# A change to a kernel

A Trainium2 kernel in raw Bass. Each change is traced through the code before it is run; then its result is given, and at the end why.

## The inputs

From the reference program:

~~~python
D_MODEL = 1024
BATCH = 1
SEQ = 512
DEPTH = 2
ALPHA = (2 * DEPTH) ** 0.25
BETA = (8 * DEPTH) ** -0.25
LN_EPS = 1e-5
A_HEADS = 8
A_HEAD_DIM = 64
IDX_HEADS = 8
IDX_DIM = 64
TOPK_MAX = 256
Q_BLOCK = 128
G_HEADS = 4
G_DK = 128
G_DV = 128
G_RANK = 16
G_TAU = 16.0
G_CHUNK = 64
M_INNER = 2 * D_MODEL
M_HEADS = 4
M_DH = M_INNER // M_HEADS
M_CONV = 4
M_QKV_BLOCK = 4
M_CHUNK = 64
D_FF = 4 * D_MODEL
A_WIDTH = A_HEADS * A_HEAD_DIM
G_WIDTH = G_HEADS * G_DV
EVEN_SPLITS = (A_HEADS * A_HEAD_DIM, A_HEAD_DIM, A_HEAD_DIM,
               IDX_HEADS * IDX_DIM, IDX_DIM, IDX_HEADS,
               G_HEADS * G_DK, G_HEADS * G_DK, G_HEADS * G_DV, G_HEADS * G_DV, G_RANK)
EVEN_COLS = sum(EVEN_SPLITS)
kernel_name = "hybrid_dsa_gla_mlstm_deepnorm"
_drawn_inputs = setup_inputs
def setup_inputs(seed: int = 0) -> dict:
    key = jax.random.key(seed)
    ks = iter(jax.random.split(key, 32))
    def nrm(shape, scale):
        return jax.random.normal(next(ks), shape, jnp.float32) * scale
    NE = (DEPTH + 1) // 2
    NO = DEPTH // 2
    nblk = M_INNER // M_QKV_BLOCK
    f_bias = jnp.linspace(3.0, 6.0, M_HEADS, dtype=jnp.float32)[None, :] + nrm((NO, M_HEADS), 0.01)
    i_bias = nrm((NO, M_HEADS), 0.1)
    return {
        "x": nrm((BATCH, SEQ, D_MODEL), 1.0),
        "ev_w_in": nrm((NE, D_MODEL, EVEN_COLS), D_MODEL ** -0.5),
        "ev_g_w2": nrm((NE, G_RANK, G_HEADS * G_DK), G_RANK ** -0.5),
        "ev_g_b2": nrm((NE, G_HEADS * G_DK), 0.1),
        "ev_g_norm": 1.0 + nrm((NE, G_HEADS, G_DV), 0.02),
        "ev_w_out": nrm((NE, A_WIDTH + G_WIDTH, D_MODEL), (A_WIDTH + G_WIDTH) ** -0.5 * BETA),
        "od_w_in": nrm((NO, D_MODEL, 2 * M_INNER), D_MODEL ** -0.5),
        "od_conv_w": nrm((NO, M_CONV, M_INNER), M_CONV ** -0.5),
        "od_conv_b": nrm((NO, M_INNER), 0.02),
        "od_w_q": nrm((NO, nblk, M_QKV_BLOCK, M_QKV_BLOCK), M_QKV_BLOCK ** -0.5),
        "od_w_k": nrm((NO, nblk, M_QKV_BLOCK, M_QKV_BLOCK), M_QKV_BLOCK ** -0.5),
        "od_w_v": nrm((NO, nblk, M_QKV_BLOCK, M_QKV_BLOCK), M_QKV_BLOCK ** -0.5),
        "od_w_gate": nrm((NO, 3 * M_INNER, 2 * M_HEADS), (3 * M_INNER) ** -0.5),
        "od_b_gate": jnp.concatenate([i_bias, f_bias], axis=-1),
        "od_skip": 1.0 + nrm((NO, M_INNER), 0.02),
        "od_norm": 1.0 + nrm((NO, M_HEADS, M_DH), 0.02),
        "od_w_out": nrm((NO, M_INNER, D_MODEL), M_INNER ** -0.5 * BETA),
        "ln1_g": 1.0 + nrm((DEPTH, D_MODEL), 0.02),
        "ln1_b": nrm((DEPTH, D_MODEL), 0.02),
        "ln2_g": 1.0 + nrm((DEPTH, D_MODEL), 0.02),
        "ln2_b": nrm((DEPTH, D_MODEL), 0.02),
        "mlp_w1": nrm((DEPTH, D_MODEL, D_FF), D_MODEL ** -0.5),
        "mlp_w2": nrm((DEPTH, D_FF, D_MODEL), D_FF ** -0.5 * BETA),
    }
def setup_inputs(seed=0):
    import zlib
    import numpy as np
    out = dict(_drawn_inputs(seed))
    spreads = {}
    factors = {'ev_g_w2': 3.042,
     'ev_g_b2': 7.019,
     'ev_g_norm': 8.0,
     'od_conv_b': 4.598,
     'od_skip': 8.0,
     'od_norm': 8.0}
    for name, (base, spread) in spreads.items():
        noise = np.random.default_rng([zlib.crc32(name.encode()), seed]).standard_normal(out[name].shape)
        drawn = base * np.exp(spread * noise) if base else spread * noise
        out[name] = __import__('jax').numpy.asarray(drawn.astype(out[name].dtype))
    for name, factor in factors.items():
        out[name] = (out[name] * factor).astype(out[name].dtype)
    return out
~~~

## The kernel

This version passes the check below. Parts that the changes do not touch are left out, as marked.

~~~python
from contextlib import ExitStack
import concourse.bass as bass
from concourse import mybir
F32 = mybir.dt.float32
F32R = mybir.dt.float32r
U32 = mybir.dt.uint32
ALU = mybir.AluOpType
ACT = mybir.ActivationFunctionType
AX = mybir.AxisListType
P = 128
SLOTS = 8
WIDE = 512
# ... lines 13 to 15 left out
A_HEADS, A_DIM, TOPK = 8, 64, 128
G_HEADS, G_DIM, G_RANK, G_TAU = 4, 128, 16, 16.0
M_HEADS, M_CONV, M_BLK = 4, 4, 4
def hybrid_trunk(nc, x, ev_w_in, ev_g_w2, ev_g_b2, ev_g_norm, ev_w_out, od_w_in, od_conv_w, od_conv_b,
                 od_w_q, od_w_k, od_w_v, od_w_gate, od_b_gate, od_skip, od_norm, od_w_out,
                 ln1_g, ln1_b, ln2_g, ln2_b, mlp_w1, mlp_w2, out):
    _, S, D = x.shape
    T = S // P
    KD = D // P
    DEPTH = ln1_g.shape[0]
    ALPHA = (2 * DEPTH) ** 0.25
    FF = mlp_w1.shape[2]
    CH = FF // WIDE
    INNER = od_w_out.shape[1]
    DH = INNER // M_HEADS
    CT = DH // P
# ... lines 32 to 46 left out
    LAPS = [column_lap(w_in, IQ, 512), small_lap, column_lap(w_in, AQ, 512), column_lap(w_in, GQ, 512),
            column_lap(w_in, GK, 512), column_lap(w_in, GV, 512), column_lap(w_in, GR, 512),
            column_lap(ev_w_out[0], 0, WIDE), column_lap(ev_w_out[0], WIDE, WIDE)]
    L_IQ, L_SMALL, L_AQ, L_GQ, L_GK, L_GV, L_GR, L_WO = range(8)
    WIDTHS = {L_SMALL: 232}
    def add_mlp(layer):
        base = len(LAPS)
# ... lines 54 to 59 left out
    L_MLP0 = add_mlp(0)
    L_XM = len(LAPS)
    for h in range(M_HEADS):
        LAPS.append(column_lap(od_w_in[0], h * WIDE, WIDE))
    L_GATE, L_PROJ = {}, {}
# ... lines 65 to 71 left out
    L_MLP1 = add_mlp(1)
    N_LAPS = len(LAPS)
    top = ExitStack()
    def sem(name):
        return top.enter_context(nc.semaphore(name))
    def sbuf(scope, name, shape, dt=F32):
        return scope.enter_context(nc.sbuf_tensor(name, shape, dt))
    with top:
        resid = sbuf(top, "resid", [P, T, D])
        xT_hi = sbuf(top, "xT_hi", [P, KD, S], F32R)
        xT_lo = sbuf(top, "xT_lo", [P, KD, S], F32R)
        w_raw = sbuf(top, "w_raw", [P, SLOTS, WIDE])
        w_hi = sbuf(top, "w_hi", [P, SLOTS, WIDE], F32R)
        w_lo = sbuf(top, "w_lo", [P, SLOTS, WIDE], F32R)
        ident = sbuf(top, "ident", [P, P])
        eps = sbuf(top, "eps", [P, 1])
        ones = sbuf(top, "ones", [P, P])
        ps = top.enter_context(nc.psum_tensor("ps", [P, 8, WIDE], F32))
        w_landed = [sem(f"w_landed{k}") for k in range(SLOTS)]
        w_rounded = sem("w_rounded")
        w_split = sem("w_split")
        w_used = sem("w_used")
        xp_done = sem("xp_done")
        xp_hi = sem("xp_hi")
        xp_lo = sem("xp_lo")
        added = sem("added")
        consts = sem("consts")
        dve_step = sem("dve_step")
        act_step = sem("act_step")
        pool_step = sem("pool_step")
        n_step = {"dve": 0, "act": 0, "pool": 0}
        n_added = [0]
        n_xp = [0]
        def stepper(eng, name, semaphore):
            def step(ins):
                n_step[name] += 1
                ins.then_inc(semaphore, 1)
                eng.wait_ge(semaphore, n_step[name])
            return step
        def load_tile(sp, lap, k, parts):
            if not (isinstance(lap, int) and lap == 0):
# ... lines 113 to 121 stand in the diff
            return (lap + 1 + (len(small_lap(0)) - 1 if before else 0)) * 16
        def round_tile(act, lap, k, width=WIDE):
            act.wait_ge(w_landed[k], landed(lap))
            if not (isinstance(lap, int) and lap == 0):
                act.wait_ge(w_used, lap * SLOTS + k - SLOTS + 1)
            act.activation(w_hi[:, k, 0:width], w_raw[:, k, 0:width], ACT.Copy).then_inc(w_rounded, 1)
        def split_tile(dve, lap, k, width=WIDE):
# ... lines 129 to 137 stand in the diff
                for k in ks:
                    split_tile(dve, lap, k, WIDTHS.get(lap, WIDE) if isinstance(lap, int) else WIDE)
        def tile_T(pe, k, a_hi, a_lo, outs, first, last):
            for dst, c0, cn in outs:
                pe.matmul(dst, w_hi[:, k, c0:c0 + cn], a_hi, start=first, stop=False)
                pe.matmul(dst, w_hi[:, k, c0:c0 + cn], a_lo, start=False, stop=False)
                mm = pe.matmul(dst, w_lo[:, k, c0:c0 + cn], a_hi, start=False, stop=last)
            mm.then_inc(w_used, 1)
        def tile_N(pe, k, a_hi, a_lo, bank0, first, last):
            for t in range(T):
                ts = slice(t * P, (t + 1) * P)
                pe.matmul(ps[:, bank0 + t, :], a_hi[:, ts], w_hi[:, k, :], start=first, stop=False)
                pe.matmul(ps[:, bank0 + t, :], a_hi[:, ts], w_lo[:, k, :], start=False, stop=False)
                mm = pe.matmul(ps[:, bank0 + t, :], a_lo[:, ts], w_hi[:, k, :], start=False, stop=last)
# ... lines 152 to 156 left out
        def lap_N(pe, lap, bank0):
            for k in range(SLOTS):
                pe.wait_ge(w_split, lap * SLOTS + k + 1)
                tile_N(pe, k, xT_hi[:, k, :], xT_lo[:, k, :], bank0, k == 0, k == SLOTS - 1)
        def lap_rows(pe, lap, a_hi, a_lo, bank_left, bank_right, before_left, before_right):
            for half, bank0, before in ((0, bank_left, before_left), (1, bank_right, before_right)):
                before()
# ... lines 164 to 169 stand in the diff
            return (lap + 1) * SLOTS
        def add_half(dve, half, bank0):
            for t in range(T):
                r = resid[:, t, half * WIDE:(half + 1) * WIDE]
                dve.tensor_tensor(r, ps[:, bank0 + t, :], r, ALU.add).then_inc(added, 1)
        def transpose_pe(pe, src, t):
# ... lines 176 to 196 stand in the diff
        g_w2_all = sbuf(even, "g_w2", [64 + G_RANK, WIDE])
        g_w2 = g_w2_all[64:64 + G_RANK, :]
        g_b2 = sbuf(even, "g_b2", [65, WIDE])[64:65, :]
        x_landed, params = sem("x_landed"), sem("params")
        with nc.Block() as block:
            @block.sync
            def _(sp):
                for t in range(T):
                    sp.dma_start(resid[:, t, :], x[0, t * P:(t + 1) * P, :]).then_inc(x_landed, 16)
                load_lap(sp, 0)
                load_lap(sp, 1)
# ... lines 208 to 231 left out
            def _(pe):
                pe.wait_ge(consts, 1)
                pe.wait_ge(x_landed, 16 * T)
                for t in range(T):
                    transpose_pe(pe, resid, t)
            @block.scalar
            def _(act):
                act.dma_start(g_w2, ev_g_w2[0]).then_inc(params, 16)
                act.dma_start(g_b2, ev_g_b2[0:1, :]).then_inc(params, 16)
                for t in range(T):
                    transpose_act(act, 0, t)
                    act.mul(resid[:, t, :], resid[:, t, :], ALPHA)
                round_lap(act, 0)
            @block.vector
            def _(dve):
                for t in range(T):
                    transpose_dve(dve, 0, t)
                split_lap(dve, 0)
        n_xp[0] = 8
        gla_in = ExitStack()
# ... lines 252 to 280 left out
            def _(sp):
                for lap in range(L_IQ + 2, L_GR + 3):
                    load_lap(sp, lap)
# ... lines 284 to 389 left out
            def _(pool):
                step = stepper(pool, "pool", pool_step)
                def causal(ap, fill):
                    return pool.affine_select(out=ap, in_=ap, compare_op=ALU.is_ge, fill=fill, base=0,
                                              pattern=[[-1, P]], channel_multiplier=1)
                step(pool.memset(key_mask[:, 0, 0:P], 0.0))
                causal(key_mask[:, 0, 0:P], MASKED).then_inc(mask_ready, 1)
                for b in range(1, T):
                    pool.wait_ge(score_added, b * A_HEADS)
                    causal(score[:, b - 1, b * P:(b + 1) * P], NEG).then_inc(causal_done, 1)
                for b in range(1, T):
                    pool.wait_ge(chosen, b)
                    causal(key_mask[:, b, b * P:(b + 1) * P], MASKED).then_inc(mask_ready, 1)
# ... lines 403 to 520 left out
        with nc.Block() as block:
            @block.sync
            def _(sp):
                sp.dma_start(g_norm[:], ev_g_norm[0:1].rearrange("o h d -> o (h d)").broadcast_to([P, WIDE])
                             ).then_inc(g_norm_landed, 16)
# ... lines 526 to 638 left out
            def _(dve):
# ... lines 640 to 689 left out
                for c in range(T):
# ... lines 691 to 695 left out
                    for h in range(G_HEADS):
                        ins = dve.bn_aggr(g_mv[:, h, :], g_stat[:, h, :])
# ... lines 698 to 701 left out
                    for h in range(G_HEADS):
                        hs = slice(h * P, (h + 1) * P)
                        ins = dve.tensor_scalar(diff[:, 0, hs], ps[:, 4 + c, hs], g_mv[:, h, 0:1],
                                                g_std[:, c % 2, h:h + 1], ALU.subtract, ALU.mult)
                    step(ins)
                    dve.wait_ge(sg_ready, c + 1)
# ... lines 708 to 731 stand in the diff
                    transpose_dve(dve, base, t)
# ... lines 733 to 821 stand in the diff
            h_lo = sbuf(own, f"h_lo{m}", [P, 2, 4, S], F32R)
            HB = m * CH * 4
            AB = n_added[0]
            up = lambda c: L0 + 2 * c - 1
            down = lambda c: L0 + 2 * c + 2
            last = CH - 1
            DOWN_LAST = L0 + 2 * CH - 1
            assert CH % 2 == 0
# ... lines 830 to 842 stand in the diff
                        for k in range(SLOTS):
                            pe.wait_ge(w_split, lap * SLOTS + k + 1)
                            tile_T(pe, k, xT_hi[:, k, :], xT_lo[:, k, :], full_banks(bank0), k == 0, k == SLOTS - 1)
                    def down_chunk(c, lap, par, bank_left, left_free, right_free):
                        pe.wait_ge(h_ready, HB + c * 4 + 4)
                        lap_rows(pe, lap, lambda kk: h_hi[:, par, kk, :], lambda kk: h_lo[:, par, kk, :],
                                 bank_left, 4 - bank_left, left_free, right_free)
                    def both(c, par, first=False):
# ... lines 851 to 853 left out
                        down_chunk(c, down(c), par, 4 * par,
                                   (lambda: None) if first else (lambda: pe.wait_ge(added, AB + c * 8)),
                                   lambda: pe.wait_ge(h_relu, HB + c * 4 + 8))
                    pe.wait_ge(xp_lo, n_xp[0])
                    up_chunk(0, L0, 0)
                    both(0, 0, first=True)
# ... lines 860 to 867 stand in the diff
                        act.wait_ge(w_used, lap * SLOTS + SLOTS)
                        act.wait_ge(h_ready, HB + c * 4) if not isinstance(c, int) or HB + c else None
                        for j in range(4):
                            act.activation(r_buf[:, j, :], ps[:, bank0 + j, :], ACT.Relu).then_inc(h_relu, 1)
                        if deep:
                            act.wait_ge(w_used, (lap - 1) * SLOTS)
                        for j in range(4):
                            act.wait_ge(h_relu, HB + c * 4 + j + 1)
                            act.activation(h_hi[:, par, j, :], r_buf[:, j, :], ACT.Square).then_inc(h_rounded, 1)
                    def both(c, par):
# ... lines 878 to 890 stand in the diff
                        for j in range(4):
                            dve.wait_ge(h_rounded, HB + c * 4 + j + 1)
                            dve.tensor_tensor(r_buf[:, j, :], r_buf[:, j, :], r_buf[:, j, :], ALU.mult).then_inc(h_sq, 1)
                        for j in range(4):
                            dve.wait_ge(h_sq, HB + c * 4 + j + 1)
                            dve.tensor_tensor(h_lo[:, par, j, :], r_buf[:, j, :], h_hi[:, par, j, :].bitcast(F32),
                                              ALU.subtract).then_inc(h_ready, 1)
                    def add_down(half, lap, bank0):
                        dve.wait_ge(w_used, lap * SLOTS + 4 + 4 * half)
                        add_half(dve, half, bank0)
                    def both(c, par):
                        split_lap(dve, down(c))
                        rest(c + 1, 1 - par)
                        split_lap(dve, up(c + 2), range(4))
# ... lines 905 to 926 stand in the diff
        val = sbuf(odd, "val", [P, T, INNER])
        qk_blk = sbuf(odd, "qk_blk", [P, NC, M_BLK])
        bd_mask = sbuf(odd, "bd_mask", [P, P // M_BLK, M_BLK])
# ... lines 930 to 951 left out
        PAD = M_CONV - 1
        N_PARAMS = 28
        with nc.Block() as block:
            @block.sync
            def _(sp):
# ... lines 957 to 970 left out
                for d in range(M_BLK):
                    for i in range(3):
                        param(g_rows[d:P:M_BLK, i, :, :], od_w_gate[0, i * INNER:(i + 1) * INNER].rearrange(
# ... lines 974 to 979 stand in the diff
            def _(pool):
                step = stepper(pool, "pool", pool_step)
                pool.memset(xm[:, :, :, 0:PAD], 0.0).then_inc(od_zero, 1)
# ... lines 983 to 996 left out
            def _(pe):
# ... lines 998 to 1025 left out
                pe.wait_ge(xm_out, CT * M_HEADS)
                from_group(M_HEADS - 1)
            @block.scalar
            def _(act):
# ... lines 1030 to 1035 stand in the diff
                    if g == 0:
                        act.wait_ge(od_zero, 2)
                        act.wait_ge(od_params, 16 * N_PARAMS)
# ... lines 1039 to 1043 left out
                    for j in range(CT):
# ... lines 1045 to 1047 left out
                        act.activation(conv[:, ct % 2, :], ps[:, j, :], ACT.Identity, bias=conv_b[:, ct:ct + 1],
                                       scale=conv_w[:, PAD, ct:ct + 1]).then_inc(conv0, 1)
# ... lines 1050 to 1055 left out
            def _(dve):
# ... lines 1057 to 1063 left out
                for i in range(3):
# ... lines 1065 to 1067 left out
                    if i == 1:
                        step(dve.tensor_tensor(g_fold[:, 0, :, :], g_fold[:, 0, :, :], g_fold[:, 1, :, :], ALU.add))
                dve.tensor_copy(g_mat[:, :, :, 0:4], g_fold[:, :, :, 0:4]).then_inc(fold_done, 1)
                dve.tensor_copy(g_mat[:, :, :, 32:36], g_fold[:, :, :, 4:8]).then_inc(fold_done, 1)
                def values_out(g):
# ... lines 1073 to 1078 stand in the diff
                        ct = g * CT + j
                        dve.wait_ge(conv0, ct + 1)
                        for tap in range(PAD):
                            ins = dve.scalar_tensor_tensor(out=conv[:, ct % 2, :], in0=xm[:, g % 2, j, tap:tap + S],
# ... lines 1083 to 1098 left out
        b_row = sbuf(rows, "b_row", [4, S])
# ... lines 1100 to 1105 left out
        sig_ready = sem("sig_ready")
        with nc.Block() as block:
            @block.sync
            def _(sp):
                load_lap(sp, L_GATE[0] + 2)
            @block.gpsimd
            def _(pool):
                step = stepper(pool, "pool", pool_step)
                pool.memset(one_row[:], 1.0).then_inc(row_const, 1)
                step(pool.memset(above[:], 0.0))
                step(pool.affine_select(out=above[:], in_=above[:], compare_op=ALU.is_ge, fill=MASKED, base=0,
                                        pattern=[[1, P]], channel_multiplier=-1))
            @block.scalar
            def _(act):
                step = stepper(act, "act", act_step)
                act.activation(i_row[:], gate_x[0:4, :], ACT.Identity, bias=gate_b[0:4, :])
                step(act.activation(f_rows[32:36, 0, :], gate_x[32:36, :], ACT.Identity, bias=gate_b[32:36, :]))
                step(act.activation(f_rows[32:36, 1, :], f_rows[32:36, 0, :], ACT.Abs))
                step(act.activation(f_rows[32:36, 1, :], f_rows[32:36, 1, :], ACT.Exp, scale=-1.0))
                act.activation(f_rows[32:36, 1, :], f_rows[32:36, 1, :], ACT.Ln, bias=1.0).then_inc(f_ready, 1)
                act.wait_ge(m_done, 1)
                act.activation(m_row[:], m_row[:], ACT.Exp, scale=-1.0).then_inc(em_ready, 1)
                round_lap(act, L_GATE[0] + 1)
                act.wait_ge(w_used, lap_done(L_GATE[0]))
                for t in range(T):
                    act.activation(hg[:, t, :], ps[:, 4 + t, :], ACT.Sigmoid).then_inc(sig_ready, 1)
# ... lines 1132 to 1148 left out
            def _(pe):
                lap_N(pe, L_GATE[0], 4)
                pe.wait_ge(a_ready, 1)
                for t in range(T):
                    pe.transpose(ps[:, 0, t * 4:t * 4 + 4], a_row[:, t * P:(t + 1) * P], ident[0:4, 0:4])
                pe.wait_ge(em_ready, 1)
                for t in range(T):
                    mm = pe.transpose(ps[:, 0, (T + t) * 4:(T + t) * 4 + 4], m_row[:, t * P:(t + 1) * P],
                                      ident[0:4, 0:4])
                mm.then_inc(cols_done, 1)
        rows.close()
        heads = ExitStack()
# ... lines 1161 to 1168 left out
        y_hi = sbuf(heads, "y_hi", [P, CT, S], F32R)
        y_lo = sbuf(heads, "y_lo", [P, CT, S], F32R)
# ... lines 1171 to 1173 left out
        den_mm, den_ready, num_mm, h_gated, h_var, h_stdr, h_normed = (
            sem("den_mm"), sem("den_ready"), sem("num_mm"), sem("h_gated"), sem("h_var"), sem("h_stdr"),
            sem("h_normed"))
        hT_mm, xs_ready, y_f32, y_rounded, y_ready = (sem("hT_mm"), sem("xs_ready"), sem("y_f32"), sem("y_rounded"),
                                                      sem("y_ready"))
        AB = n_added[0]
# ... lines 1180 to 1190 stand in the diff
                    for j in range(CT):
                        if h >= 1:
                            pool.wait_ge(z_mm, CT * (h - 1) + j + 1)
                        pool.tensor_tensor(
# ... lines 1195 to 1200 stand in the diff
                    pe.matmul(ps[:, far(h) + 3, :], ident[0:M_HEADS, h:h + 1].broadcast_to([M_HEADS, P]), neg_M[:], start=True, stop=True).then_inc(m_bc, 1)
                    for j in range(CT):
                        pe.wait_ge(bdqk_ready, h * CT + j + 1)
# ... lines 1204 to 1207 left out
                def dots(h):
                    pe.wait_ge(z_out, CT * (h + 1))
                    for i in range(T):
                        n = (T - i) * P
                        for j in range(CT):
                            mm = pe.matmul(ps[:, far(h) + i, 0:n], xcT[:, h * CT + j, i * P:(i + 1) * P],
# ... lines 1214 to 1217 left out
                def numerators(h):
# ... lines 1219 to 1223 left out
                    for t in range(T):
                        for i in range(t + 1):
                            mm = pe.matmul(ps[:, near(h) + t, :], lhs(i, t), val[:, i, h * DH:(h + 1) * DH],
                                           start=(i == 0), stop=(i == t))
                        mm.then_inc(num_mm, 1)
                def turn(h):
                    pe.wait_ge(h_normed, T * (h + 1))
                    for j in range(CT):
                        if h < LAST:
                            pe.wait_ge(z_out, CT * (h + 1) + j + 1)
                        for t in range(T):
                            mm = pe.transpose(ps[:, near(h) + j, t * P:(t + 1) * P], hg[:, t, j * P:(j + 1) * P],
                                              ident[:])
# ... lines 1237 to 1248 stand in the diff
                            pe.wait_ge(w_split, L_PROJ[h] * SLOTS + half * 4 + kk + 1)
                            tile_N(pe, half * 4 + kk, y_hi[:, kk, :], y_lo[:, kk, :], bank0, kk == 0, kk == 3)
                start(0)
                dots(0)
                for h in range(M_HEADS):
                    numerators(h)
                    if h < LAST:
                        pe.wait_ge(den_ready, h + 1)
                        lap_N(pe, L_GATE[h + 1], far(h))
# ... lines 1258 to 1268 stand in the diff
                    act.wait_ge(m_bc, h + 1)
                    act.activation(neg_all[:], ps[:, far(h) + 3, :], ACT.Copy).then_inc(m_bc_out, 1)
                    for j in range(CT):
                        act.wait_ge(z_mm, CT * h + j + 1)
                        act.activation(zT[:, j, :], ps[:, far(h) + j, :], ACT.Copy).then_inc(z_out, 1)
                def exponentials(h):
                    for i in range(T):
                        act.wait_ge(diag_ready, T * h + i + 1)
                        bias = a_col[:, 0, i, h:h + 1]
                        if i < T - 1:
                            act.activation(wts[:, OFF[i] + P:OFF[i] + (T - i) * P], neg_all[:, (i + 1) * P:], ACT.Exp,
                                           bias=bias)
# ... lines 1281 to 1283 left out
                for h in range(M_HEADS):
# ... lines 1285 to 1293 left out
                    for j in range(CT):
                        act.wait_ge(y_f32, CT * h + j + 1)
                        act.activation(y_hi[:, j, :], hg[:, j, :], ACT.Copy).then_inc(y_rounded, 1)
                    if h < LAST:
                        act.wait_ge(y_ready, CT * (h + 1))
                        act.wait_ge(w_used, lap_done(L_GATE[h + 1]))
# ... lines 1300 to 1306 stand in the diff
                def diagonals(h):
                    dve.wait_ge(m_bc_out, h + 1)
                    for i in range(T):
                        dve.tensor_tensor(wts[:, OFF[i]:OFF[i] + P], neg_all[:, i * P:(i + 1) * P], above[:],
                                          ALU.add).then_inc(diag_ready, 1)
# ... lines 1312 to 1321 left out
                for h in range(M_HEADS):
# ... lines 1323 to 1350 left out
                    for j in range(CT):
                        ct = h * CT + j
                        dve.scalar_tensor_tensor(out=hg[:, j, :], in0=ps[:, near(h) + j, :], scalar=norm_c[:, ct:ct + 1],
                                                 in1=xcT[:, ct, :], op0=ALU.mult, op1=ALU.add).then_inc(y_f32, 1)
                    for j in range(CT):
# ... lines 1356 to 1376 stand in the diff
def kernel(**inputs):
    import numpy as _np
    import concourse.bacc as _bacc
# ... lines 1380 to 1392 left out
~~~

## The check

Each version is built for the chip and then run in the instruction-level simulator with its race detector on. The run must end, and the outputs must be finite and agree with the reference within bounds. A version can fail by a data race, a semaphore race, a deadlock, NaN or inf, wrong values, a read of memory that it has not written, or a refusal by the build. The simulator fills memory that was never written with NaN and refuses most reads of bytes that still belong to an earlier tile.

## Change 1, to the kernel above

~~~diff
--- before.py
+++ after.py
@@ -113,9 +113,9 @@
                 sp.wait_ge(w_split, lap * SLOTS + k - SLOTS + 1)
             for col, src in parts:
                 sp.dma_start(w_raw[:, k, col:col + src.shape[1]], src).then_inc(w_landed[k], 16)
-        def load_lap(sp, lap):
+        def load_lap(sp, lap, ks=range(SLOTS)):
             if lap < N_LAPS:
-                for k in range(SLOTS):
+                for k in ks:
                     load_tile(sp, lap, k, LAPS[lap](k))
         def landed(lap):
             before = not isinstance(lap, int) or lap >= L_SMALL
@@ -129,9 +129,9 @@
             dve.wait_ge(w_rounded, lap * SLOTS + k + 1)
             dve.tensor_tensor(w_lo[:, k, 0:width], w_raw[:, k, 0:width], w_hi[:, k, 0:width].bitcast(F32),
                               ALU.subtract).then_inc(w_split, 1)
-        def round_lap(act, lap):
+        def round_lap(act, lap, ks=range(SLOTS)):
             if not isinstance(lap, int) or lap < N_LAPS:
-                for k in range(SLOTS):
+                for k in ks:
                     round_tile(act, lap, k, WIDTHS.get(lap, WIDE) if isinstance(lap, int) else WIDE)
         def split_lap(dve, lap, ks=range(SLOTS)):
             if not isinstance(lap, int) or lap < N_LAPS:
@@ -164,6 +164,26 @@
                 for kk in range(4):
                     pe.wait_ge(w_split, lap * SLOTS + half * 4 + kk + 1)
                     tile_N(pe, half * 4 + kk, a_hi(kk), a_lo(kk), bank0, kk == 0, kk == 3)
+        def by_tokens(pe, lap, parts, space, final=False):
+            for t in range(T):
+                ts = slice(t * P, (t + 1) * P)
+                for slots, a_hi, a_lo, bank0 in parts:
+                    for kk, k in enumerate(slots):
+                        if t == 0:
+                            pe.wait_ge(w_split, lap * SLOTS + k + 1)
+                        first, end = kk == 0, k == slots[-1]
+                        pe.matmul(ps[:, bank0 + t, :], a_hi(kk)[:, ts], w_hi[:, k, :], start=first, stop=False)
+                        pe.matmul(ps[:, bank0 + t, :], a_hi(kk)[:, ts], w_lo[:, k, :], start=False, stop=False)
+                        mm = pe.matmul(ps[:, bank0 + t, :], a_lo(kk)[:, ts], w_hi[:, k, :], start=False, stop=end)
+                        if t == T - 1:
+                            mm.then_inc(w_used, 1)
+                        elif k == SLOTS - 1:
+                            mm.then_inc(token_done, 1)
+                if t >= 2 and not final:
+                    norm_pe(pe, space, t - 2)
+            if not final:
+                for t in range(T - 2, T):
+                    norm_pe(pe, space, t)
         def full_banks(bank0):
             return [(ps[:, bank0 + j, :], j * P, P) for j in range(4)]
         def lap_done(lap):
@@ -176,21 +196,112 @@
             for half in range(2):
                 for j in range(4):
                     c = (4 * half + j) * P
-                    mm = pe.transpose(ps[:, 2 * t + half, j * P:(j + 1) * P], src[:, t, c:c + P], ident[:])
+                    mm = pe.transpose(ps[:, 4 * half + t, j * P:(j + 1) * P], src[:, t, c:c + P], ident[:])
                 mm.then_inc(xp_done, 1)
         def bank_as_tiles(b):
             return ps[:, b, :].rearrange("p (k q) -> p k q", k=4)
         def transpose_act(act, base, t):
             for half in range(2):
                 act.wait_ge(xp_done, base + 2 * t + half + 1)
-                act.activation(xT_hi[:, 4 * half:4 * half + 4, t * P:(t + 1) * P], bank_as_tiles(2 * t + half),
+                act.activation(xT_hi[:, 4 * half:4 * half + 4, t * P:(t + 1) * P], bank_as_tiles(4 * half + t),
                                ACT.Copy).then_inc(xp_hi, 1)
         def transpose_dve(dve, base, t):
             for half in range(2):
                 ap = (slice(None), slice(4 * half, 4 * half + 4), slice(t * P, (t + 1) * P))
                 dve.wait_ge(xp_hi, base + 2 * t + half + 1)
-                dve.tensor_tensor(xT_lo[ap], bank_as_tiles(2 * t + half), xT_hi[ap].bitcast(F32),
+                dve.tensor_tensor(xT_lo[ap], bank_as_tiles(4 * half + t), xT_hi[ap].bitcast(F32),
                                   ALU.subtract).then_inc(xp_lo, 1)
+        gb_landed, norm_var, norm_std, norm_scaled, norm_y = (sem("gb_landed"), sem("norm_var"), sem("norm_std"),
+                                                              sem("norm_scaled"), sem("norm_y"))
+        token_done = sem("token_done")
+        out_stored = sem("out_stored")
+        n_norm = [0]
+        HEAD_KS, TAIL_KS = range(0, 4), range(4, SLOTS)
+        def norm_space(scope, g_row, b_row, g_all=None, b_all=None):
+            i = n_norm[0]
+            n_norm[0] += 1
+            g_all = sbuf(scope, f"ln_g{i}", [P, D]) if g_all is None else g_all
+            b_all = sbuf(scope, f"ln_b{i}", [P, D]) if b_all is None else b_all
+            return (i, g_row, b_row, g_all, b_all, sbuf(scope, f"ln_stat{i}", [P, T, 2, 6]),
+                    sbuf(scope, f"ln_mv{i}", [P, T, 2]), sbuf(scope, f"ln_rstd{i}", [P, T]))
+        def norm_load(sp, space):
+            i, g_row, b_row, g_all, b_all = space[:5]
+            sp.dma_start(g_all[:], g_row.broadcast_to([P, D])).then_inc(gb_landed, 16)
+            sp.dma_start(b_all[:], b_row.broadcast_to([P, D])).then_inc(gb_landed, 16)
+        def norm_store(sp, space):
+            for t in range(T):
+                sp.wait_ge(norm_y, space[0] * T + t + 1)
+                sp.dma_start(out[0, t * P:(t + 1) * P, :], resid[:, t, :]).then_inc(out_stored, 16)
+            sp.wait_ge(out_stored, 16 * T)
+        def norm_dve(dve, space, lap, adds, final=False):
+            i, _, _, g_all, b_all, stat, mv, rstd = space
+            step = stepper(dve, "dve", dve_step)
+            done, base = i * T, n_xp[0]
+            def statistics(t):
+                if t < T - 1:
+                    dve.wait_ge(token_done, i * (T - 1) + t + 1)
+                else:
+                    dve.wait_ge(w_used, lap_done(lap))
+                for half, bank0 in adds:
+                    r = resid[:, t, half * WIDE:(half + 1) * WIDE]
+                    dve.tensor_tensor(r, ps[:, bank0 + t, :], r, ALU.add).then_inc(added, 1)
+                    n_added[0] += 1
+                dve.wait_ge(added, n_added[0])
+                dve.bn_stats(stat[:, t, 0, :], resid[:, t, 0:WIDE])
+                step(dve.bn_stats(stat[:, t, 1, :], resid[:, t, WIDE:]))
+                dve.bn_aggr(mv[:, t, :], stat[:, t, :, :].rearrange("p a b -> p (a b)")).then_inc(norm_var, 1)
+            def scale(t):
+                dve.wait_ge(norm_var, done + t + 1)
+                dve.wait_ge(norm_std, done + t + 1)
+                step(dve.reciprocal(rstd[:, t:t + 1], rstd[:, t:t + 1]))
+                ins = dve.tensor_scalar(resid[:, t, :], resid[:, t, :], mv[:, t, 0:1], rstd[:, t:t + 1],
+                                        ALU.subtract, ALU.mult)
+                if t < T - 1:
+                    ins.then_inc(norm_scaled, 1)
+                else:
+                    step(ins)
+                    dve.wait_ge(gb_landed, 32 * (i + 1))
+                    dve.tensor_tensor(resid[:, t, :], resid[:, t, :], g_all[:], ALU.mult).then_inc(norm_scaled, 1)
+            statistics(0)
+            for t in range(T):
+                if t + 1 < T:
+                    statistics(t + 1)
+                scale(t)
+                if t >= 2 and not final:
+                    transpose_dve(dve, base, t - 2)
+            if not final:
+                transpose_dve(dve, base, T - 2)
+                split_lap(dve, lap + 1, HEAD_KS)
+                transpose_dve(dve, base, T - 1)
+        def norm_pool(pool, space):
+            i, _, _, g_all, b_all = space[:5]
+            step = stepper(pool, "pool", pool_step)
+            pool.wait_ge(gb_landed, 32 * (i + 1))
+            for t in range(T):
+                pool.wait_ge(norm_scaled, i * T + t + 1)
+                if t < T - 1:
+                    step(pool.tensor_tensor(resid[:, t, :], resid[:, t, :], g_all[:], ALU.mult))
+                pool.tensor_tensor(resid[:, t, :], resid[:, t, :], b_all[:], ALU.add).then_inc(norm_y, 1)
+        def norm_act(act, space, lap, final=False):
+            i, mv, rstd = space[0], space[6], space[7]
+            def root(t):
+                act.wait_ge(norm_var, i * T + t + 1)
+                act.activation(rstd[:, t:t + 1], mv[:, t, 1:2], ACT.Sqrt, bias=eps[:, 0:1]).then_inc(norm_std, 1)
+            def turned(t):
+                if not final:
+                    transpose_act(act, n_xp[0], t)
+                    act.mul(resid[:, t, :], resid[:, t, :], ALPHA)
+            for t in range(T):
+                root(t)
+                if t >= 2:
+                    turned(t - 2)
+            turned(T - 2)
+            if not final:
+                round_lap(act, lap + 1, HEAD_KS)
+            turned(T - 1)
+        def norm_pe(pe, space, t):
+            pe.wait_ge(norm_y, space[0] * T + t + 1)
+            transpose_pe(pe, resid, t)
         even = ExitStack()
         level_mask = sbuf(even, "level_mask", [P, 8, P])
         tri_tau = sbuf(even, "tri_tau", [P, P])
@@ -708,24 +819,29 @@
                     step(dve.tensor_tensor(cat[:, c, WIDE:], o_norm, gr[:, c, :], ALU.mult))
         gla.close()
         base = n_xp[0]
+        n_xp[0] += 8
+        space = norm_space(gla_in, ln1_g[0:1], ln1_b[0:1])
         with nc.Block() as block:
             @block.sync
             def _(sp):
+                norm_load(sp, space)
                 load_lap(sp, L_MLP0)
-                load_lap(sp, L_MLP0 + 1)
+                load_lap(sp, L_MLP0 + 1, HEAD_KS)
             @block.tensor
             def _(pe):
                 for t in range(T):
                     transpose_pe(pe, cat, t)
                 pe.wait_ge(xp_lo, base + 8)
                 lap_N(pe, L_WO, 0)
-                lap_N(pe, L_WO + 1, 4)
+                pe.wait_ge(xp_lo, base + 8)
+                by_tokens(pe, L_WO + 1, [(range(SLOTS), lambda k: xT_hi[:, k, :], lambda k: xT_lo[:, k, :], 4)],
+                          space)
             @block.scalar
             def _(act):
                 for t in range(T):
                     transpose_act(act, base, t)
                 round_lap(act, L_WO + 1)
-                round_lap(act, L_MLP0)
+                norm_act(act, space, L_WO + 1)
             @block.vector
             def _(dve):
                 for t in range(T):
@@ -733,89 +849,19 @@
                 split_lap(dve, L_WO + 1)
                 dve.wait_ge(w_used, lap_done(L_WO))
                 add_half(dve, 0, 0)
-                split_lap(dve, L_MLP0)
-                dve.wait_ge(w_used, lap_done(L_WO + 1))
-                add_half(dve, 1, 4)
+                n_added[0] += T
+                norm_dve(dve, space, L_WO + 1, [(1, 4)])
+            @block.gpsimd
+            def _(pool):
+                norm_pool(pool, space)
         n_xp[0] += 8
-        n_added[0] += 8
         gla_in.close()
         even.close()
-        gb_landed, norm_var, norm_std, norm_scaled, norm_y = (sem("gb_landed"), sem("norm_var"), sem("norm_std"),
-                                                              sem("norm_scaled"), sem("norm_y"))
-        out_stored = sem("out_stored")
-        n_norm = [0]
-        def norm_stage(g_row, b_row, last=False):
-            own = ExitStack()
-            i = n_norm[0]
-            g_all = sbuf(own, f"ln_g{i}", [P, D])
-            b_all = sbuf(own, f"ln_b{i}", [P, D])
-            stat = sbuf(own, f"ln_stat{i}", [P, T, 2, 6])
-            mv = sbuf(own, f"ln_mv{i}", [P, T, 2])
-            rstd = sbuf(own, f"ln_rstd{i}", [P, T])
-            base, done = n_xp[0], i * T
-            with nc.Block() as block:
-                @block.sync
-                def _(sp):
-                    sp.dma_start(g_all[:], g_row.broadcast_to([P, D])).then_inc(gb_landed, 16)
-                    sp.dma_start(b_all[:], b_row.broadcast_to([P, D])).then_inc(gb_landed, 16)
-                    if last:
-                        for t in range(T):
-                            sp.wait_ge(norm_y, done + t + 1)
-                            sp.dma_start(out[0, t * P:(t + 1) * P, :], resid[:, t, :]).then_inc(out_stored, 16)
-                        sp.wait_ge(out_stored, 16 * T)
-                @block.vector
-                def _(dve):
-                    step = stepper(dve, "dve", dve_step)
-                    def statistics(t):
-                        dve.bn_stats(stat[:, t, 0, :], resid[:, t, 0:WIDE])
-                        step(dve.bn_stats(stat[:, t, 1, :], resid[:, t, WIDE:]))
-                        dve.bn_aggr(mv[:, t, :], stat[:, t, :, :].rearrange("p a b -> p (a b)")).then_inc(norm_var, 1)
-                    def scale(t):
-                        dve.wait_ge(norm_std, done + t + 1)
-                        step(dve.reciprocal(rstd[:, t:t + 1], rstd[:, t:t + 1]))
-                        step(dve.tensor_scalar(resid[:, t, :], resid[:, t, :], mv[:, t, 0:1], rstd[:, t:t + 1],
-                                               ALU.subtract, ALU.mult))
-                        dve.wait_ge(gb_landed, 32 * (i + 1))
-                        dve.tensor_tensor(resid[:, t, :], resid[:, t, :], g_all[:], ALU.mult).then_inc(norm_scaled, 1)
-                    statistics(0)
-                    dve.wait_ge(norm_var, done + 1)
-                    for t in range(T):
-                        if t + 1 < T:
-                            statistics(t + 1)
-                        scale(t)
-                        if t >= 2 and not last:
-                            transpose_dve(dve, base, t - 2)
-                    if not last:
-                        transpose_dve(dve, base, T - 2)
-                        transpose_dve(dve, base, T - 1)
-                @block.gpsimd
-                def _(pool):
-                    for t in range(T):
-                        pool.wait_ge(norm_scaled, done + t + 1)
-                        pool.tensor_tensor(resid[:, t, :], resid[:, t, :], b_all[:], ALU.add).then_inc(norm_y, 1)
-                @block.scalar
-                def _(act):
-                    for t in range(T):
-                        act.wait_ge(norm_var, done + t + 1)
-                        act.activation(rstd[:, t:t + 1], mv[:, t, 1:2], ACT.Sqrt, bias=eps[:, 0:1]).then_inc(norm_std, 1)
-                    if not last:
-                        for t in range(T):
-                            transpose_act(act, base, t)
-                            act.mul(resid[:, t, :], resid[:, t, :], ALPHA)
-                if not last:
-                    @block.tensor
-                    def _(pe):
-                        for t in range(T):
-                            pe.wait_ge(norm_y, done + t + 1)
-                            transpose_pe(pe, resid, t)
-            own.close()
-            n_norm[0] += 1
-            if not last:
-                n_xp[0] += 8
         h_relu, h_rounded, h_sq, h_ready = sem("h_relu"), sem("h_rounded"), sem("h_sq"), sem("h_ready")
         n_mlp = [0]
-        def mlp_stage(layer, L0):
+        def mlp_stage(layer, L0, final=False):
             own = ExitStack()
+            space = norm_space(own, ln2_g[layer:layer + 1], ln2_b[layer:layer + 1])
             m = n_mlp[0]
             r_buf = sbuf(own, f"r_buf{m}", [P, 4, S])
             h_hi = sbuf(own, f"h_hi{m}", [P, 2, 4, S], F32R)
@@ -830,13 +876,18 @@
             with nc.Block() as block:
                 @block.sync
                 def _(sp):
+                    load_lap(sp, L0 + 1, TAIL_KS)
+                    norm_load(sp, space)
                     with sp.Fori(0, CH - 2) as c:
                         for k in range(SLOTS):
                             load_tile(sp, down(c), k, row_lap(mlp_w2[layer], c * WIDE)(k))
                         for k in range(SLOTS):
                             load_tile(sp, up(c + 2), k, up_lap(layer, c + 2)(k))
-                    for lap in (down(CH - 2), DOWN_LAST, DOWN_LAST + 1, DOWN_LAST + 2):
+                    for lap in (down(CH - 2), DOWN_LAST, DOWN_LAST + 1):
                         load_lap(sp, lap)
+                    load_lap(sp, DOWN_LAST + 2, HEAD_KS)
+                    if final:
+                        norm_store(sp, space)
                 @block.tensor
                 def _(pe):
                     def up_chunk(c, lap, bank0):
@@ -860,8 +911,10 @@
                     with pe.Fori(0, CH // 2 - 1) as i:
                         both(i * 2 + 1, 1)
                         both(i * 2 + 2, 0)
-                    down_chunk(last, DOWN_LAST, 1, 0, lambda: pe.wait_ge(added, AB + last * 8 - 4),
-                               lambda: pe.wait_ge(added, AB + last * 8))
+                    pe.wait_ge(h_ready, HB + last * 4 + 4)
+                    pe.wait_ge(added, AB + last * 8)
+                    h_parts = (lambda kk: h_hi[:, 1, kk, :], lambda kk: h_lo[:, 1, kk, :])
+                    by_tokens(pe, DOWN_LAST, [(range(4), *h_parts, 0), (range(4, 8), *h_parts, 4)], space, final)
                 @block.scalar
                 def _(act):
                     def squares(c, lap, par, bank0, deep=True):
@@ -878,13 +931,14 @@
                         round_lap(act, down(c))
                         squares(c + 1, up(c + 1), 1 - par, 4 - 4 * par)
                         round_lap(act, up(c + 2))
+                    round_lap(act, L0, TAIL_KS)
                     round_lap(act, L0 + 1)
                     squares(0, L0, 0, 0, deep=False)
                     both(0, 0)
                     with act.Fori(0, CH // 2 - 1) as i:
                         both(i * 2 + 1, 1)
                         both(i * 2 + 2, 0)
-                    round_lap(act, DOWN_LAST + 1)
+                    norm_act(act, space, DOWN_LAST, final)
                 @block.vector
                 def _(dve):
                     def rest(c, par):
@@ -905,22 +959,23 @@
                         add_down(0, down(c), 4 * par)
                         split_lap(dve, up(c + 2), range(4, 8))
                         add_down(1, down(c), 4 - 4 * par)
+                    split_lap(dve, L0, TAIL_KS)
                     split_lap(dve, L0 + 1)
                     rest(0, 0)
                     both(0, 0)
                     with dve.Fori(0, CH // 2 - 1) as i:
                         both(i * 2 + 1, 1)
                         both(i * 2 + 2, 0)
-                    split_lap(dve, DOWN_LAST + 1, range(4))
-                    add_down(0, DOWN_LAST, 0)
-                    split_lap(dve, DOWN_LAST + 1, range(4, 8))
-                    add_down(1, DOWN_LAST, 4)
+                    n_added[0] += 8 * last
+                    norm_dve(dve, space, DOWN_LAST, [(0, 0), (1, 4)], final)
+                @block.gpsimd
+                def _(pool):
+                    norm_pool(pool, space)
             own.close()
             n_mlp[0] += 1
-            n_added[0] += 8 * CH
-        norm_stage(ln1_g[0:1], ln1_b[0:1])
+            if not final:
+                n_xp[0] += 8
         mlp_stage(0, L_MLP0)
-        norm_stage(ln2_g[0:1], ln2_b[0:1])
         odd = ExitStack()
         NC = INNER // P
         xcT = sbuf(odd, "xcT", [P, NC, S])
@@ -974,6 +1029,7 @@
                             "(t j e) g -> j t (e g)", t=NC, e=M_BLK))
                     param(k_rows[d:P:M_BLK, :, :], od_w_k[0].rearrange("(t j) d e -> j t (d e)", t=NC))
                 assert n_params[0] == N_PARAMS
+                load_lap(sp, L_XM + 1, TAIL_KS)
                 for lap in range(L_XM + 2, L_GATE[0] + 2):
                     load_lap(sp, lap)
             @block.gpsimd
@@ -1030,6 +1086,7 @@
                 def silu(ct):
                     act.wait_ge(conv_done, ct + 1)
                     act.activation(xcT[:, ct, :], conv[:, ct % 2, :], ACT.Silu).then_inc(xc_ready, 1)
+                round_lap(act, L_XM, TAIL_KS)
                 for g in range(M_HEADS):
                     round_lap(act, L_XM + g + 1)
                     act.wait_ge(w_used, lap_done(L_XM + g))
@@ -1073,6 +1130,7 @@
                     for ct in range(g * CT, (g + 1) * CT):
                         dve.wait_ge(v_mm, ct + 1)
                         dve.tensor_copy(val[:, :, ct * P:(ct + 1) * P], bank_as_tiles(4 + ct % 3)).then_inc(v_out, 1)
+                split_lap(dve, L_XM, TAIL_KS)
                 for g in range(M_HEADS):
                     split_lap(dve, L_XM + g + 1)
                     for j in range(CT):
@@ -1180,11 +1238,17 @@
         near = lambda h: 4 if h % 2 == 0 else 0
         far = lambda h: 4 - near(h)
         LAST = M_HEADS - 1
+        space = norm_space(heads, ln1_g[1:2], ln1_b[1:2], val[:, 0, 0:D], val[:, 1, 0:D])
+        assert 2 * DH >= D
         with nc.Block() as block:
             @block.sync
             def _(sp):
-                for lap in range(L_GATE[0] + 3, L_MLP1 + 2):
+                for lap in range(L_GATE[0] + 3, L_MLP1 + 1):
+                    if lap == L_PROJ[2]:
+                        sp.wait_ge(num_mm, 2 * T)
+                        norm_load(sp, space)
                     load_lap(sp, lap)
+                load_lap(sp, L_MLP1 + 1, HEAD_KS)
             @block.gpsimd
             def _(pool):
                 for h in range(M_HEADS):
@@ -1195,6 +1259,7 @@
                             bd_qk[:, j, :].rearrange("p (j e) -> p j e", e=M_BLK), bd_mask[:],
                             qk_blk[:, h * CT + j, :].unsqueeze(1).broadcast_to([P, P // M_BLK, M_BLK]),
                             ALU.mult).then_inc(bdqk_ready, 1)
+                norm_pool(pool, space)
             @block.tensor
             def _(pe):
                 def start(h):
@@ -1237,12 +1302,9 @@
                         mm.then_inc(hT_mm, 1)
                 def project(h):
                     pe.wait_ge(y_f32, CT * (h + 1))
-                    def right():
-                        if h < LAST:
-                            pe.wait_ge(sig_ready, T * (h + 2))
                     for half, bank0 in ((0, near(h)), (1, far(h))):
                         if half:
-                            right()
+                            pe.wait_ge(sig_ready, T * (h + 2))
                         for kk in range(4):
                             if half == 0:
                                 pe.wait_ge(y_ready, CT * h + kk + 1)
@@ -1258,11 +1320,15 @@
                         pe.wait_ge(h_gated, T * (h + 1))
                         start(h + 1)
                     turn(h)
-                    project(h)
                     if h < LAST:
+                        project(h)
                         pe.wait_ge(added, AB + 8 * h + 4)
                         dots(h + 1)
                         pe.wait_ge(added, AB + 8 * (h + 1))
+                pe.wait_ge(y_ready, CT * M_HEADS)
+                y_parts = (lambda kk: y_hi[:, kk, :], lambda kk: y_lo[:, kk, :])
+                by_tokens(pe, L_PROJ[LAST], [(range(4), *y_parts, near(LAST)), (range(4, 8), *y_parts, far(LAST))],
+                          space)
             @block.scalar
             def _(act):
                 def start(h):
@@ -1300,7 +1366,8 @@
                         for t in range(T):
                             act.activation(hg[:, t, :], ps[:, far(h) + t, :], ACT.Sigmoid).then_inc(sig_ready, 1)
                         exponentials(h + 1)
-                    round_lap(act, L_PROJ[h] + 1)
+                        round_lap(act, L_PROJ[h] + 1)
+                norm_act(act, space, L_PROJ[LAST])
             @block.vector
             def _(dve):
                 step = stepper(dve, "dve", dve_step)
@@ -1356,21 +1423,21 @@
                         dve.wait_ge(y_rounded, CT * h + j + 1)
                         dve.tensor_tensor(y_lo[:, j, :], hg[:, j, :], y_hi[:, j, :].bitcast(F32),
                                           ALU.subtract).then_inc(y_ready, 1)
-                    lap = L_PROJ[h]
-                    split_lap(dve, lap + 1, range(4))
-                    dve.wait_ge(w_used, lap * SLOTS + 4)
-                    add_half(dve, 0, near(h))
-                    split_lap(dve, lap + 1, range(4, 8))
-                    dve.wait_ge(w_used, lap * SLOTS + 8)
-                    add_half(dve, 1, far(h))
                     if h < LAST:
+                        lap = L_PROJ[h]
+                        split_lap(dve, lap + 1, range(4))
+                        dve.wait_ge(w_used, lap * SLOTS + 4)
+                        add_half(dve, 0, near(h))
+                        split_lap(dve, lap + 1, range(4, 8))
+                        dve.wait_ge(w_used, lap * SLOTS + 8)
+                        add_half(dve, 1, far(h))
                         weights(h + 1)
-        n_added[0] += 8 * M_HEADS
+                n_added[0] += 8 * LAST
+                norm_dve(dve, space, L_PROJ[LAST], [(0, near(LAST)), (1, far(LAST))])
+        n_xp[0] += 8
         heads.close()
         odd.close()
-        norm_stage(ln1_g[1:2], ln1_b[1:2])
-        mlp_stage(1, L_MLP1)
-        norm_stage(ln2_g[1:2], ln2_b[1:2], last=True)
+        mlp_stage(1, L_MLP1, final=True)
 _INS = ["x", "ev_w_in", "ev_g_w2", "ev_g_b2", "ev_g_norm", "ev_w_out", "od_w_in", "od_conv_w", "od_conv_b",
         "od_w_q", "od_w_k", "od_w_v", "od_w_gate", "od_b_gate", "od_skip", "od_norm", "od_w_out",
         "ln1_g", "ln1_b", "ln2_g", "ln2_b", "mlp_w1", "mlp_w2"]
~~~

### Trace

1. Hunks in order.
- `load_lap`, `round_lap`: gain a `ks` subset argument.
- `by_tokens`: a lap's matmuls ordered by token t; new semaphore `token_done`; `w_used` raised only at t = 3.
- `transpose_*`: bank `2*t+half` becomes `4*half+t`.
- The norm becomes helpers: `norm_space/load/store/dve/pool/act/pe`. Gamma for t<3 moves to Pool; T-1 stays on DVE.
- Even output block: norm 0 merged, `ln_g0/b0/stat/mv/rstd` in `gla_in`, next lap's slots 0–3 prefetched.
- `norm_stage` removed.
- `mlp_stage`: norm merged, `final` flag, tail slots 4–7 of L0 handled at the start.
- Odd block: tail of L_XM, then tail load of L_XM+1.
- Heads block: norm merged, gamma and beta put in `val[:, 0, 0:D]` and `val[:, 1, 0:D]`, the last projection through `by_tokens`.
- The final calls lose their `norm_stage`.

2. Weight slot order over block boundaries. Are `w_rounded` and `w_split` still raised in slot order? `norm_act` rounds lap+1 slots 0–3, and the next block rounds 4–7 (`round_lap(act, L0, TAIL_KS)`), then L0+1. DVE follows the same order. SP: L_MLP0 whole, then L_MLP0+1 slots 0–3, each waiting `w_split` ≥ L_MLP0*8+k+1, which is exactly the head split in `norm_dve`. The tail load waits counts L0*8+5..8, given by `split_lap(dve, L0, TAIL_KS)`. For MLP 0 with CH = 8: the loop loads L0+2..L0+13, then 14, 15, 16 and the head of 17; L0+16 is L_XM. The odd block loads the tail of L_XM+1 before L_XM+2. No slot is skipped or doubled.

3. Are `w_hi` slots overwritten while token 3 still needs them? Rounding lap+1 slot k waits `w_used` ≥ lap*8+k+1, and `by_tokens` increments only under `if t == T - 1`, slots 0..7 in order. Matmuls complete in program order, so earlier tokens have finished too.

4. `token_done`: raised at k = 7 for t = 0, 1, 2, so 3 per norm. Norm i waits `i*3+t+1`; i=0: 1, 2, 3; i=3: 10, 11, 12. Where two parts exist, k = 7 is in the second part, so both halves of the token are complete. Token 3 waits `lap_done(lap)` on `w_used`.

5. Deadlock in the merged norm? PE: tokens 0, 1, 2, then `norm_pe(0)`, token 3, `norm_pe(1)`, 2, 3. DVE: statistics 0, 1, scale 0, statistics 2, scale 1, statistics 3, scale 2, transpose 0, scale 3, transpose 1, 2, head split, transpose 3. ACT: root 0, 1, 2, turned 0, root 3, turned 1, 2, head round, turned 3.
 - `norm_pe(0)` needs `norm_y` 1, which needs scale 0, which needs root 0 and token 1 done; all precede it.
 - Statistics 3 needs token 3, behind `norm_pe(0)` only.
 - Scale 3 needs root 3, behind turned 0, which needs `xp_done` from `norm_pe(0)`.
 - Transpose 1 on DVE needs turned 1, after root 3.
 - The head split needs the head round, after turned 2; turned 3 follows both.
 The order is acyclic. With `final`, turned and `norm_pe` vanish and SP stores on `norm_y`.

6. PSUM banks. `norm_pe(0)` writes banks 0 and 4 while token 3 will go to 3 and 7. Bank 4 held token 0; its reader is the add in `statistics(0)`, ordered by `added`, scale, `norm_scaled`, `norm_y`. In the even output block bank 0 held the left half, read by `add_half(dve, 0, 0)`; `n_added` is 4 after it, and statistics 0 waits 5. Token t's transposes always reuse banks t and 4+t, after the adds of t. ACT and DVE share a transposed bank only after `xp_hi`. This explains the renumbering: the old `2*t+half` would have hit bank 3 for token 1. The initial and `cat` transposes fill all eight banks; the latter are fenced by `xp_lo` ≥ base+8.

7. Does ACT overwrite `xT_hi` that `by_tokens` still reads? Only the even output block uses it as operand. Turned 0 writes columns 0–127; token 3 reads 384–511. Token 0's matmuls precede the `xp_done` being awaited. Disjoint or ordered.

8. Base values. `n_xp`: 8, raised to 16 before the block (cat base 8, norm base 16), 24 after; MLP 0 waits 24, norm base 24, then 32; heads norm 32, then 40; MLP 1 waits 40. `n_added`: 4+4 = 8; MLP 0: +56, +8 = 72; heads: +24, +8 = 104. `AB` is taken before each block. PE waits AB+56 before the last down, which frees banks 0–7 of chunk 6.

9. DVE hazards in scale: `mv` is guarded by `norm_var`, `rstd` by `norm_std` and a step, `resid` by a step before gamma at T-1. For t<3 Pool does gamma after `norm_scaled`, with a step before beta. ACT's ALPHA multiply follows both `xp_done` waits, after PE read `resid`. The bn_stats pair is followed by one step on the later instruction before bn_aggr; the DRAIN alone is no fence. The earlier bn_stats has at least that whole instruction and its wait behind it, on a strict FIFO engine.

10. `val` reuse. Who still reads `val[:, 0:2, 0:1024]`? With DH = 512 these are heads 0 and 1. `numerators(h)` raises `num_mm` T times, so `sp.wait_ge(num_mm, 2 * T)` = 8 means head 1 is complete. Does that wait stall a load head 1 needs? It precedes L_PROJ[2], consumed at h = 2; head 1 uses L_GATE[2] and L_PROJ[1], earlier if the lap list (left out) follows use order. `gb_landed` 32*(i+1) counts both full DMAs, every earlier one already awaited.

11. Last head. Removed `project(3)` waited `y_f32` and `y_ready`; now `y_ready` ≥ 16 covers all. near(3) = 0, far(3) = 4; the turn's bank reads precede `y_f32` and so `y_ready`. Head 2 still rounds and splits L_PROJ[3]; L_MLP1's head moves to the norm. `right()` lost only its conditional, since h<3 now.

12. Odd block: tail round and split come before the group loop. DVE's fold work precedes its split; a wait there on PE's x projection would block, but the printed fold lines need only parameters. The rest is left out.

13. Space. MLP: top about 97 KiB, plus 40 KiB of h/r buffers and 8 KiB of gamma/beta, fits. Heads grow by about 240 bytes; the total cannot be formed. The even block gains 8.3 KiB after `gla.close()`.

14. Operands: Pool touches only SBUF; new matmuls write whole banks, start at kk = 0 and stop at the last slot, one group per bank.

15. Weighing: no fault found. The riskiest access is the DMA into `val`, closed by `sp.wait_ge(num_mm, 2 * T)`; next is the early transpose into banks t and 4+t, closed by `norm_y`. Remaining doubt lies in left-out lines and space in the heads block. The forecast is a pass.

Verdict before the run: it passes the check (chance of passing: 83 in 100).

### Result

The version passed the check.

## Why change 1 passed

A near version deadlocked:

~~~text
DeadlockException: Deadlock detected!
simulate(): machine quiescent with 5 timeline(s) still parked — deadlock:
  Core 0: PL waits for SP, SP waits for DVE, DVE waits for PL.
  The program has branches, so an instruction said to be still to come may never run.
  Core 0: PL is stuck at I-3967 (EventSemaphore, just after kernel.py:284): barrier_Pool_Activation_PE_DVE_SP_gather (Sem96) is 3 and must be >= 4. SP I-3964 (Drain, just before kernel.py:229) would add 1, but comes 5 instructions after I-3453, where SP is stuck; 20 more instructions would add to it.
[cut]
~~~

From that version to this one:

~~~diff
--- before.py
+++ after.py
@@ -114,7 +114,7 @@
             for col, src in parts:
                 sp.dma_start(w_raw[:, k, col:col + src.shape[1]], src).then_inc(w_landed[k], 16)
-        def load_lap(sp, lap):
+        def load_lap(sp, lap, ks=range(SLOTS)):
             if lap < N_LAPS:
-                for k in range(SLOTS):
+                for k in ks:
                     load_tile(sp, lap, k, LAPS[lap](k))
         def landed(lap):
@@ -827,5 +827,5 @@
                 norm_load(sp, space)
                 load_lap(sp, L_MLP0)
-                load_lap(sp, L_MLP0 + 1)
+                load_lap(sp, L_MLP0 + 1, HEAD_KS)
             @block.tensor
             def _(pe):
@@ -877,4 +877,5 @@
                 @block.sync
                 def _(sp):
+                    load_lap(sp, L0 + 1, TAIL_KS)
                     norm_load(sp, space)
                     with sp.Fori(0, CH - 2) as c:
@@ -883,6 +884,7 @@
                         for k in range(SLOTS):
                             load_tile(sp, up(c + 2), k, up_lap(layer, c + 2)(k))
-                    for lap in (down(CH - 2), DOWN_LAST, DOWN_LAST + 1, DOWN_LAST + 2):
+                    for lap in (down(CH - 2), DOWN_LAST, DOWN_LAST + 1):
                         load_lap(sp, lap)
+                    load_lap(sp, DOWN_LAST + 2, HEAD_KS)
                     if final:
                         norm_store(sp, space)
@@ -1028,4 +1030,5 @@
                     param(k_rows[d:P:M_BLK, :, :], od_w_k[0].rearrange("(t j) d e -> j t (d e)", t=NC))
                 assert n_params[0] == N_PARAMS
+                load_lap(sp, L_XM + 1, TAIL_KS)
                 for lap in range(L_XM + 2, L_GATE[0] + 2):
                     load_lap(sp, lap)
@@ -1241,9 +1244,10 @@
             @block.sync
             def _(sp):
-                for lap in range(L_GATE[0] + 3, L_MLP1 + 2):
+                for lap in range(L_GATE[0] + 3, L_MLP1 + 1):
                     if lap == L_PROJ[2]:
                         sp.wait_ge(num_mm, 2 * T)
                         norm_load(sp, space)
                     load_lap(sp, lap)
+                load_lap(sp, L_MLP1 + 1, HEAD_KS)
             @block.gpsimd
             def _(pool):
~~~

The easiest break was a prefetch crossing a block seam. `load_tile` makes slot k of a lap wait for `w_split` at `lap * SLOTS + k - SLOTS + 1`, so slots 4 to 7 of `L_MLP0 + 1` need `L_MLP0` slots 4 to 7 split, counts L_MLP0*8+5 to +8. Of `L_MLP0`, DVE splits only slots 0 to 3 in the even output block, by `split_lap(dve, lap + 1, HEAD_KS)`; the tail split, `split_lap(dve, L0, TAIL_KS)`, stands in the next block.

`load_lap(sp, L_MLP0 + 1, HEAD_KS)` keeps SP to waits its own block satisfies, and `load_lap(sp, L0 + 1, TAIL_KS)` issues the rest after the seam.

The near version loaded all eight slots there. The message shows the ring: SP waits for DVE, DVE for PL, and PL sits at the gather barrier, which is 3 and must be 4 because SP's Drain is missing. The stuck SP wait is likely slot 4 of `L_MLP0 + 1`, the first such seam; the message does not name its semaphore. The `DOWN_LAST + 2` load of the first MLP and the `L_MLP1 + 1` load have the same shape and would likely have hung next (not run).

The rule comes from the code's waits and the message's barrier.

The trace in hindsight. The forecast was right. Step 2 decided it: SP's waits on the head are "exactly the head split in `norm_dve`", with the tail counts met in the next block. It did not name the barrier that makes the split of the loads necessary, and step 15 ranked other accesses as riskiest.

Step 6 is false for one block: "token 3 will go to 3 and 7" holds for the MLP and heads, but in the even output block token 3 writes bank 7 only. Step 13's "gains 8.3 KiB" is 8192 + 240 = 8432 bytes, 8.23 KiB.

Steps 10 and 11 rested on the left-out lap list, step 12 on left-out group code, and step 13 on an unformed total. The pass settles these doubts for the simulator and the build's space, not for a chip.

To carry over. When a change splits a lap's rounding and splitting across two blocks that end in an all-engine barrier, check for each load that the exact count it awaits is reached by instructions before that barrier. Then check that the remaining slots are loaded once, in order, after it.
